# A change to a kernel

A Trainium2 kernel in Tile for eight cores. Each change is traced through the code before it is run; then its result is given, and at the end why.

## The inputs

From the reference program:

~~~python
D_MODEL = 1024
BATCH = 1
SEQ = 512
DEPTH = 2
DEC_BATCH = 1
DEC_SEQ = 512
PAST_LEN = 128
N_META = 16
GRID_W = 64
Q_BLOCK = 128
RMS_EPS = 1e-6
ROPE_THETA = 10000.0
MLA_HEADS = 4
MLA_Q_RANK = 384
MLA_KV_RANK = 256
MLA_NOPE = 128
MLA_ROPE = 64
MLA_V = 128
MLA_QK = MLA_NOPE + MLA_ROPE
CONV_DIM = D_MODEL // 2
CONV_WIDTH = 3
IN0_SPLITS = (MLA_Q_RANK, MLA_KV_RANK, MLA_ROPE, CONV_DIM, CONV_DIM, CONV_DIM)
IN0_DIM = MLA_Q_RANK + MLA_KV_RANK + MLA_ROPE + 3 * CONV_DIM
MIX0_DIM = MLA_HEADS * MLA_V + CONV_DIM
GQA_Q_HEADS = 8
GQA_KV_HEADS = 2
GQA_GROUP = GQA_Q_HEADS // GQA_KV_HEADS
GQA_HEAD_DIM = 128
AXIAL_DIM = GQA_HEAD_DIM // 2
IN1_DIM = (GQA_Q_HEADS + 2 * GQA_KV_HEADS) * GQA_HEAD_DIM
MIX1_DIM = GQA_Q_HEADS * GQA_HEAD_DIM
FFN_HIDDEN = ((8 * D_MODEL + 3 * 256 - 1) // (3 * 256)) * 256
N_EVEN = (DEPTH + 1) // 2
N_ODD = DEPTH // 2
kernel_name = 'hybrid_mla_conv_gqa_axial_encoder'
_drawn_inputs = setup_float32
def setup_float32(seed: int = 0) -> dict:
    key = jax.random.key(0)
    ks = jax.random.split(key, 22)
    def dense(k, shape, fan_in):
        return jax.random.normal(k, shape, jnp.float32) * fan_in ** -0.5
    def gain(k, shape):
        return 1.0 + 0.02 * jax.random.normal(k, shape, jnp.float32)
    return {
        'x_prompt': jax.random.normal(ks[0], (BATCH, SEQ, D_MODEL), jnp.float32),
        'x_sample': jax.random.normal(ks[1], (DEC_BATCH, DEC_SEQ, D_MODEL), jnp.float32),
        'meta_tokens': jax.random.normal(ks[2], (N_META, D_MODEL), jnp.float32),
        'mix_norm_g': gain(ks[3], (DEPTH, D_MODEL)),
        'ffn_norm_g': gain(ks[4], (DEPTH, D_MODEL)),
        'mla_w_in': dense(ks[5], (N_EVEN, D_MODEL, IN0_DIM), D_MODEL),
        'mla_q_a_g': gain(ks[6], (N_EVEN, MLA_Q_RANK)),
        'mla_kv_a_g': gain(ks[7], (N_EVEN, MLA_KV_RANK)),
        'mla_w_uq': dense(ks[8], (N_EVEN, MLA_Q_RANK, MLA_HEADS * MLA_QK), MLA_Q_RANK),
        'mla_w_ukv': dense(ks[9], (N_EVEN, MLA_KV_RANK, MLA_HEADS * (MLA_NOPE + MLA_V)), MLA_KV_RANK),
        'mla_q_g': gain(ks[10], (N_EVEN, MLA_QK)),
        'mla_k_g': gain(ks[11], (N_EVEN, MLA_QK)),
        'conv_w': dense(ks[12], (N_EVEN, CONV_WIDTH, CONV_DIM), CONV_WIDTH),
        'even_w_out': dense(ks[13], (N_EVEN, MIX0_DIM, D_MODEL), MIX0_DIM),
        'gqa_w_qkv': dense(ks[14], (N_ODD, D_MODEL, IN1_DIM), D_MODEL),
        'gqa_q_g': gain(ks[15], (N_ODD, GQA_HEAD_DIM)),
        'gqa_k_g': gain(ks[16], (N_ODD, GQA_HEAD_DIM)),
        'odd_w_out': dense(ks[17], (N_ODD, MIX1_DIM, D_MODEL), MIX1_DIM),
        'ffn_w1': dense(ks[18], (DEPTH, D_MODEL, FFN_HIDDEN), D_MODEL),
        'ffn_w3': dense(ks[19], (DEPTH, D_MODEL, FFN_HIDDEN), D_MODEL),
        'ffn_w2': dense(ks[20], (DEPTH, FFN_HIDDEN, D_MODEL), FFN_HIDDEN),
    }
def setup_float32(seed=0):
    import zlib
    import numpy as np
    out = dict(_drawn_inputs(seed))
    spreads = {}
    factors = {'ffn_norm_g': 3.177,
     'mla_q_a_g': 8.0,
     'mla_kv_a_g': 8.0,
     'mla_q_g': 8.0,
     'mla_k_g': 8.0,
     'gqa_q_g': 24.251,
     'gqa_k_g': 23.796}
    for name, (base, spread) in spreads.items():
        noise = np.random.default_rng([zlib.crc32(name.encode()), seed]).standard_normal(out[name].shape)
        drawn = base * np.exp(spread * noise) if base else spread * noise
        out[name] = jnp.asarray(drawn.astype(out[name].dtype))
    for name, factor in factors.items():
        out[name] = (out[name] * factor).astype(out[name].dtype)
    return out
def setup_inputs():
    return {k: jnp.asarray(v).astype(jnp.bfloat16) for k, v in setup_float32(0).items()}
~~~

## The kernel

This version passes the check below. Parts that the changes do not touch are left out, as marked.

~~~python
import numpy as np
import ml_dtypes
from concourse import mybir, bass
from concourse.libnrt import PhysicalAddress, get_dma_mask_from_physical, logical_to_physical_core_id
BF = mybir.dt.bfloat16
F16 = mybir.dt.float16
F32 = mybir.dt.float32
ACT = mybir.ActivationFunctionType
ALU = mybir.AluOpType
AX = mybir.AxisListType
POOL = mybir.EngineType.Pool
EPS = 1e-6
SQ = 0.25
NW = 9
GROUP = [list(range(8))]
ALL = ("core_a", "core_b", "hbm")
def input_shard_spec():
    return {
        "x_prompt": (None, ALL, None),
        "x_sample": (None, ALL, None),
        "meta_tokens": (ALL, None),
        "ffn_w1": (None, None, "hbm"),
        "ffn_w3": (None, None, "hbm"),
        "ffn_w2": (None, "hbm", None),
    }
def _tables():
    def freqs(dim):
        return (np.float32(10000.0) ** (-np.arange(0, dim, 2, dtype=np.float32) / np.float32(dim))).astype(np.float32)
# ... lines 29 to 33 left out
    for c in range(8):
        pos = np.concatenate([16 + 64 * c + np.arange(64), 2 * c + np.arange(2)]).astype(np.float32)
        a0 = fr[:, None] * pos[None, :]
# ... lines 37 to 42 left out
        out[c, :, 3] = np.sin(a1) * sign[:, None]
    return out.reshape(8, 128, 4 * 66)
def _consts():
    ident = np.eye(128, dtype=np.float32)
    perm = np.zeros((128, 128), np.float32)
    for i in range(128):
        perm[(i // 64) * 64 + (i % 64 + 32) % 64, i] = 1.0
    return np.concatenate([ident, perm], axis=1)
def pair_send(tc, cc, out_ap, in_ap, sem):
    n = 0
    for arm in tc.SwitchCoreId([POOL], n=128):
        ph = logical_to_physical_core_id(arm.logical ^ 1, 0, trn_type="TRN2")
        pa = PhysicalAddress.from_phys(ph)
        mask = get_dma_mask_from_physical(arm.pa.phys, ph)
        n = bin(mask).count("1")
        cc.remote_dma(out_ap, in_ap, remote_sem=sem, pid=pa.pnc, routing_id=pa.rid, dma_engine_mask=mask)
    return n
def kernel(tc, ins, outs):
    nc = tc.nc
    nc.scalar.preload_act_table_set("natural_log_exp_and_others")
    with (
        tc.sbuf_pool(name="one", bufs=1) as one,
        tc.sbuf_pool(name="wp", bufs=1) as wp,
        tc.sbuf_pool(name="tmp", bufs=2) as tmp,
        tc.psum_pool(name="ps", bufs=1) as ps,
    ):
        Kernel(tc, nc, ins, outs, one, wp, tmp, ps).run()
class Kernel:
    def __init__(self, tc, nc, ins, outs, one, wp, tmp, ps):
        self.tc, self.nc, self.ins, self.outs = tc, nc, ins, outs
        self.one, self.wp, self.tmp, self.ps = one, wp, tmp, ps
        self.wdma = []
        self.flip = 0
    def T(self, name, shape, dt, tag=None, bufs=1):
        return self.one.tile(shape, dt, name=name, tag=tag or name, bufs=bufs)
    def B(self, shape, dt, name):
        return self.tmp.tile(shape, dt, name=name, tag="big", bufs=8)
    def S2(self, dt=F32):
        return self.ps.tile([128, 2, 512 if dt == F32 else 1024], dt, name="pS", tag="S", bufs=2)
    def M(self, dt=F32):
        return self.ps.tile([128, 512 if dt == F32 else 1024], dt, name="pM", tag="M", bufs=4)
    def paced(self, ins):
        self.wdma.append(ins)
        if len(self.wdma) > 3:
            self.tc.add_manual_dep(
                ins.ins, self.wdma[-4].ins.name,
                mybir.DependencyInfo(mybir.DependencyClass.Sync, mybir.DependencyReason.DATA), reason="pace",
            )
    def wload(self, name, src, k, width, tag="wc", parts=4):
        bufs = NW if tag == "wc" else 1
        t = self.wp.tile([128, k, width], BF, name=name, tag=tag, bufs=bufs)
        step = (k + parts - 1) // parts
        for a in range(0, k, step):
            b = min(k, a + step)
            self.paced(self.nc.sync.dma_start(out=t[:, a:b, :], in_=src[:, a:b, :]))
        return t
    def wcols(self, name, w2d, c0, c1, **kw):
        v = w2d.rearrange("(k p) n -> p k n", p=128)
        return self.wload(name, v[:, :, c0:c1], w2d.shape[0] // 128, c1 - c0, **kw)
    def load_ffn13(self, l):
        w1, w3 = self.ins["ffn_w1"][l], self.ins["ffn_w3"][l]
        self.w1, self.w3 = [], []
        for i, (a, b) in enumerate([(0, 512), (512, 1024), (1024, 1408)]):
            self.w1.append(self.wcols(f"w1_{l}_{i}", w1, a, b))
            self.w3.append(self.wcols(f"w3_{l}_{i}", w3, a, b))
    def load_ffn2(self, l):
        v = self.ins["ffn_w2"][l].rearrange("(k p) n -> p k n", p=128)
        self.w2 = [self.wload(f"w2_{l}_{i}", v[:, a:b, :], b - a, 1024) for i, (a, b) in enumerate([(0, 4), (4, 8), (8, 11)])]
    def rstd(self, out, ss, n, eps=EPS, mul=1.0):
        self.nc.scalar.activation(out, ss, ACT.Ln, bias=eps / mul ** 2, scale=1.0 / n / mul ** 2)
        self.nc.scalar.activation(out, out, ACT.Exp, scale=-0.5)
    def mm(self, out, lhsT, rhs, start, stop):
        self.nc.tensor.matmul(out, lhsT, rhs, start=bool(start), stop=bool(stop))
    def warm(self, n):
        p = self.M()
        for _ in range(n):
            self.mm(p[:], self.ident, self.fill[:], True, True)
    def run(self):
        nc, tc, ins = self.nc, self.tc, self.ins
        T, B, S2, M, mm = self.T, self.B, self.S2, self.M, self.mm
        V, A, G = nc.vector, nc.scalar, nc.gpsimd
        xs = [T(f"x{s}", [66, 1024], BF, f"al{s}") for s in range(2)]
        ident_b = T("identb", [128, 128], BF)
        c16 = T("c16", [128, 256], F16)
        cb = nc.inline_tensor(np.eye(128, dtype=np.float32).astype(ml_dtypes.bfloat16), name="cident")
        cf = nc.inline_tensor(_consts().astype(np.float16), name="cperm")
        ct = nc.inline_tensor(_tables(), name="ctab")
        rows0, rowsA, rowsB = T("rows0", [16, 128], BF), T("rowsA", [9, 128], BF), T("rowsB", [30, 128], BF)
        nc.sync.dma_start(out=xs[0][0:64, :], in_=ins["x_prompt"][0])
        nc.scalar.dma_start(out=ident_b[:], in_=cb[:, :])
        nc.sync.dma_start(out=xs[1][0:64, :], in_=ins["x_sample"][0])
        for s in range(2):
            nc.scalar.dma_start(out=xs[s][64:66, :], in_=ins["meta_tokens"][:, :])
        nc.gpsimd.dma_start(out=rows0[:], in_=ins["mix_norm_g"].rearrange("l (k p) -> (l k) p", p=128))
        win = ins["mla_w_in"][0]
        wlq = self.wcols("wlq", win, 0, 384, tag="wlq", parts=4)
# ... lines 139 to 151 left out
        nc.gpsimd.dma_start(out=c16[:], in_=cf[:, :])
        pid_g = nc.gpsimd.partition_id()
        tab = T("tab", [128, 4, 66], F32)
        nc.gpsimd.dma_start(out=tab[:].rearrange("p a b -> p (a b)"), in_=ct[bass.ds(pid_g, 1), :, :].rearrange("o p f -> (o p) f"))
        nc.gpsimd.dma_start(out=rowsB[0:16, :], in_=ins["ffn_norm_g"].rearrange("l (k p) -> (l k) p", p=128))
        nc.gpsimd.dma_start(out=rowsB[16:28, :], in_=ins["conv_w"].rearrange("o j (k p) -> (o j k) p", p=128))
        nc.gpsimd.dma_start(out=rowsB[28:29, :], in_=ins["gqa_q_g"][:, :])
        nc.gpsimd.dma_start(out=rowsB[29:30, :], in_=ins["gqa_k_g"][:, :])
        ones = self.ones = T("ones", [128, 128], BF)
        V.memset(ones[:], 1.0)
        omask = T("omask", [128, 2, 128], BF)
        V.memset(omask[:], 0.0)
        for i in range(2):
            V.memset(omask[64 * i:64 * i + 64, i, :], 1.0)
        eone = T("eone", [128, 128], BF)
        V.memset(eone[:], 1.5)
        self.ident = c16[:, 0:128]
        perm = c16[:, 128:256]
        self.fill = T("fill", [128, 512], F16)
        G.memset(self.fill[:], 0.0)
        self.pbuf = [T(f"pbuf{i}", [128, 640], F16) for i in range(3)]
        self.vk = T("vk", [128, 5, 128], F16)
        for t in self.pbuf:
            G.memset(t[:, 528:640], 0.0)
        G.memset(self.vk[:, 4, :], 0.0)
        sndA = T("sndA", [128, 3, 8, 66], F16, "snd1")
        sndB = T("sndB", [64, 2, 8, 66], F16, "snd2")
        rcvA = T("rcvA", [128, 3, 8, 66], F16)
        rcvB = T("rcvB", [64, 2, 8, 66], F16)
        esnd = T("esnd", [128, 32], F32)
        ercv = T("ercv", [128, 8, 32], F32)
        orcv0 = T("orcv0", [128, 8, 66], F16)
        kvrcv = T("kvrcv", [128, 2, 8, 66], F16)
        qrcv = T("qrcv", [128, 2, 8, 64], F16)
        orcv1 = [T(f"orcv1_{i}", [128, 8, 64], F16) for i in range(2)]
        hrcv = [T("hrcv0", [128, 8, 132], F16), T("hrcv1", [128, 8, 128], F16)]
        rrcv = [T("rrcv0", [128, 132], F32), T("rrcv1", [128, 128], F32)]
        prcv0 = [T(f"prcv0_{i}", [128, 4, 132], F16) for i in range(2)]
        cuts = [(0, 256), (256, 512), (512, 768), (768, 1024)]
        prcv1 = [T(f"prcv1_{i}", [128, b - a], F16) for i, (a, b) in enumerate(cuts)]
        frcv = [T(f"frcv{i}", [128, 8, b - a], BF) for i, (a, b) in enumerate(cuts)]
        shared = [rcvA, rcvB, ercv, orcv0, kvrcv, qrcv, *orcv1, *hrcv, *rrcv, *prcv0, *prcv1, *frcv]
        def bc(ap, n):
            return ap.unsqueeze(1).to_broadcast([ap.shape[0], n, ap.shape[-1]])
        def cols(ap, n):
            return ap.rearrange("p (a c) -> p a c", c=n)
        hT = T("hT", [128, 8, 132], F32, "hres", 2)
        hTs = hT[:].rearrange("p k (s c) -> p k s c", s=2)
        with tc.collective(replica_groups=GROUP, shared_outs=[t[:] for t in shared], sems=24) as cc:
            sem = iter(cc.sems)
            def a2a(dst, src, pat):
                s = next(sem)
                i = cc.remote_dma_broadcast_einops(dst, src, remote_sem=s, rearrange=pat)
                return lambda: cc.wait_inc(s, i, acquire=[dst])
            xp = [M(BF)[:].rearrange("p (k c) -> p k c", k=8) for s in range(2)]
            gp0 = M(BF)
            for s in range(2):
                for k in range(8):
                    nc.tensor.transpose(xp[s][:, k, 0:66], xs[s][:, 128 * k:128 * k + 128], ident_b[0:66, 0:66])
                if s == 0:
                    nc.tensor.transpose(gp0[:, 0:16], rows0[:], ident_b[0:16, 0:16])
            gt0 = T("gt0", [128, 16], F32)
            V.tensor_copy(gt0[:], gp0[:, 0:16])
            hi0 = T("hi0", [128, 8, 132], F16, "hn", 3)
            lo0 = T("lo0", [128, 8, 132], F16, "hn", 3)
            sq0 = B([128, 8, 132], BF, "sq0")
            hi0s, lo0s, sq0s = (t[:].rearrange("p k (s c) -> p k s c", s=2) for t in (hi0, lo0, sq0))
            g0b = gt0[:, 0:8].unsqueeze(2).to_broadcast([128, 8, 66])
            for s in range(2):
                V.tensor_tensor(hi0s[:, :, s, :], xp[s][:, :, 0:66], g0b, op=ALU.mult)
                A.activation(sq0s[:, :, s, :], xp[s][:, :, 0:66], ACT.Square)
            f = [B([128, 8, 66], F32, f"f0{s}") for s in range(2)]
            for s in range(2):
                V.tensor_tensor(f[s][:], xp[s][:, :, 0:66], g0b, op=ALU.mult)
                V.tensor_tensor(lo0s[:, :, s, :], f[s][:], hi0s[:, :, s, :], op=ALU.subtract)
                A.copy(hTs[:, :, s, :], xp[s][:, :, 0:66])
            def latent(dst, w, i, m, hx, j, last=2):
                for k in range(8):
                    mm(dst, w[:, k, 128 * i:128 * i + m], hx[:, k, :], i == 0 and j == 0 and k == 0, i == last and j == 1 and k == 7)
# ... lines 231 to 250 left out
            def split(src, nt, g0, name):
                gb = gA[:, g0:g0 + nt].unsqueeze(2).to_broadcast([128, nt, 132])
                hi, lo = T(f"lhi{name}", [128, nt, 132], F16), T(f"llo{name}", [128, nt, 132], F16)
                fg = B([128, nt, 132], F32, "fg")
                V.tensor_tensor(hi[:], src, gb, op=ALU.mult)
                V.tensor_tensor(fg[:], src, gb, op=ALU.mult)
                V.tensor_tensor(lo[:], fg[:], hi[:], op=ALU.subtract)
                return hi, lo
# ... lines 259 to 263 left out
            def conv(part, z):
                for t in range(4):
                    for k in range(8):
                        mm(z[:, t // 2, 132 * (t % 2):132 * (t % 2) + 132], wconv[part][:, k, 128 * t:128 * t + 128], hi0[:, k, :], k == 0, k == 7)
# ... lines 268 to 301 left out
            A.activation(eq[:], ssx[:, 132:264], ACT.Copy, scale=EPS / 384 * SQ * SQ, bias=0.0)
            def up(dst, w, parts, nk):
                n = 0
                for j in range(2):
                    for k in range(nk):
                        mm(dst, w(k), parts[j][:, k, :], n == 0, n == 2 * nk - 1)
                        n += 1
            def nope(raw, w, parts, nk, c0):
                for h in range(4):
                    up(raw[:, h // 2, 132 * (h % 2):132 * (h % 2) + 132], lambda k: w[:, k, h, c0:c0 + 128], parts, nk)
                return raw
# ... lines 313 to 321 left out
            A.activation(sqn[:], qn[:, :, 0:264], ACT.Square, scale=SQ)
            A.copy(pair(gcs), z0[:, :, 0:264])
            G.tensor_tensor(gcs[:], gcs[:], bc(r02[:], 4), op=ALU.mult)
            pm = M()
            mm(pm[:, 0:264], perm, qrg[:], True, True)
            mm(pm[0:64, 264:396], perm[0:64, 0:64], krg[:], True, True)
            kn = nope(S2(), wkv_h, khl, 2, 0)
            sqkn = B([128, 2, 264], F16, "sqkn")
            A.activation(sqkn[:], kn[:, :, 0:264], ACT.Square, scale=SQ)
            rq, rkn = B([128, 2, 264], F32, "rq"), B([128, 2, 264], F32, "rkn")
            for pr in range(2):
                ssq = M()
                for hh in range(2):
                    c = slice(132 * hh, 132 * hh + 132)
                    mm(ssq[:, c], ones[:], sqn[:, pr, c], True, False)
                    mm(ssq[:, c], omask[:, hh, :], qrs[:, 132 * pr:132 * pr + 132], False, False)
                    mm(ssq[:, c], eone[:], eq[:], False, True)
                self.rstd(rq[:, pr, :], ssq[:, 0:264], 192 * SQ * SQ, EPS * EPS, 192 ** -0.5)
            vn = [M(), M()]
            for h in range(4):
                up(vn[h // 2][:, 132 * (h % 2):132 * (h % 2) + 132], lambda k: wkv_h[:, k, h, 128:256], khl, 2)
            for pr in range(2):
                ssk = M()
                for hh in range(2):
                    c = slice(132 * hh, 132 * hh + 132)
                    mm(ssk[:, c], ones[:], sqkn[:, pr, c], True, False)
                    mm(ssk[:, c], ones[0:64, :], krs[:], False, True)
                self.rstd(rkn[:, pr, :], ssk[:, 0:264], 192 * SQ * SQ)
            rot = T("rotq", [128, 264], F32, "al3")
            rotk = T("rotk", [64, 132], F32)
            t2 = B([128, 264], F32, "t2")
            t2k = B([64, 132], F32, "t2k")
            G.tensor_tensor(cols(rot[:], 66), cols(qrg[:], 66), bc(tab[:, 0, :], 4), op=ALU.mult)
            V.tensor_tensor(cols(t2[:], 66), cols(pm[:, 0:264], 66), bc(tab[:, 1, :], 4), op=ALU.mult)
            G.tensor_tensor(cols(rotk[:], 66), cols(krg[:], 66), bc(tab[0:64, 0, :], 2), op=ALU.mult)
            V.tensor_tensor(cols(t2k[:], 66), cols(pm[0:64, 264:396], 66), bc(tab[0:64, 1, :], 2), op=ALU.mult)
            V.tensor_tensor(rot[:], rot[:], t2[:], op=ALU.add)
            V.tensor_tensor(rotk[:], rotk[:], t2k[:], op=ALU.add)
            flat = lambda t, i: t[:, i].rearrange("p r c -> p (r c)")
            nb = lambda ap: ap.rearrange("p (a c) -> p a c", a=2)
            V.scalar_tensor_tensor(nb(flat(sndA, 0)), qn[:, :, 0:264], gA[:, 5:6], rq[:], op0=ALU.mult, op1=ALU.mult)
            sBq = sndB[:, 0].rearrange("p (pr hh s) c -> p pr hh (s c)", pr=2, hh=2)
            for hh in range(2):
                q = slice(64 * hh, 64 * hh + 64)
                V.tensor_tensor(sBq[:, :, hh, :], nb(rot[q, :]), rq[q, :, 132 * hh:132 * hh + 132], op=ALU.mult)
            for pr in range(2):
                A.copy(flat(sndA, 2)[:, 264 * pr:264 * pr + 264], vn[pr][:, 0:264])
            V.scalar_tensor_tensor(nb(flat(sndA, 1)), kn[:, :, 0:264], gA[:, 7:8], rkn[:], op0=ALU.mult, op1=ALU.mult)
            wA = a2a(rcvA[:], sndA[:], "R p f S c -> S p f R c")
            V.tensor_tensor(sndB[:, 1].rearrange("p (h s) c -> p h (s c)", h=4), bc(rotk[:], 4),
                            rkn[0:64].rearrange("p a (b c) -> p (a b) c", b=2), op=ALU.mult)
            wB = a2a(rcvB[:], sndB[:], "R p f S c -> S p f R c")
            z1 = S2()
            conv(1, z1)
            for b in range(2):
                c4 = cu[:, 2 * b:2 * b + 2]
                z4 = z1[:, b, 0:264].rearrange("p (t s c) -> p t s c", t=2, s=2)
                g4 = gcs[:, 2 * b:2 * b + 2, :].rearrange("p t (s c) -> p t s c", s=2)
                V.tensor_tensor(c4[:, :, :, 1:65], z4[:, :, :, 0:64], g4[:, :, :, 0:64], op=ALU.mult)
                V.tensor_tensor(c4[:, :, :, 67:69], z4[:, :, :, 64:66], g4[:, :, :, 64:66], op=ALU.mult)
            z2 = S2()
            conv(2, z2)
            for b in range(2):
                V.tensor_tensor(gb[:, 2 * b:2 * b + 2, :], cols(z2[:, b, 0:264], 132), bc(r0[:], 2), op=ALU.mult)
            ev = esnd[:].rearrange("p (t s e) -> p t s e", t=4, s=2)
            for e, pos in enumerate((1, 64, 67, 68)):
                G.tensor_copy(ev[:, :, :, e], cu[:, :, :, pos])
            s3 = next(sem)
            i3 = cc.remote_dma_broadcast_einops(ercv[:], esnd[:], remote_sem=s3, repeat="R p f -> S p R f")
            wA()
            wB()
            yc = T("yc", [128, 4, 132], F16)
            def conv_tail():
                cc.wait_inc(s3, i3, acquire=[ercv[:]])
                evp = T("evp", [128, 10, 4, 2, 4], F32, "al2")
                G.memset(evp[:], 0.0)
# ... lines 398 to 415 left out
                g4 = gb[:].rearrange("p t (s c) -> p t s c", s=2)
                jobs.append((V, y4[:, :, :, 0:64], y[:, :, :, 0:64], g4[:, :, :, 0:64], ALU.mult))
                jobs.append((V, y4[:, :, :, 64:66], y[:, :, :, 66:68], g4[:, :, :, 64:66], ALU.mult))
            jobs = []
            def conv_dve(n):
                for _ in range(n):
                    E, o, x0, x1, op = jobs.pop(0)
                    E.tensor_tensor(o, x0, x1, op=op)
            conv_tail()
            for j in [j for j in jobs if j[0] is G]:
                j[0].tensor_tensor(*j[1:4], op=j[4])
            jobs = [j for j in jobs if j[0] is V]
            osnd0 = T("osnd0", [128, 528], F16, "osnd")
            fl = lambda t, i: t[:, i].rearrange("p r c -> p (r c)")
            wo = []
            def out0(last):
                if last:
                    wo.append(a2a(orcv0[:], osnd0[:].rearrange("p (s c) -> p s c", s=8), "R p S c -> S p R c"))
            self.attention("a0", [(fl(rcvA, 0), fl(rcvA, 1)), (fl(rcvB, 0), fl(rcvB, 1))], fl(rcvA, 2), 528, osnd0, 5, lambda g: out0(True), {1: lambda: conv_dve(2), 2: lambda: conv_dve(1), 3: lambda: conv_dve(2)})
            h1 = T("h1", [128, 8, 132], F32, "hres", 2)
            hg = T("hg0", [128, 8, 132], F16, "hn", 3)
            sqh = B([128, 8, 132], BF, "sqh")
            pj = [M(), M(), M()]
            where = lambda o: pj[o // 3][:, 132 * (o % 3):132 * (o % 3) + 132]
            for k in range(4, 8):
                for o in range(8):
                    mm(where(o), wout0[o // 4][:, k, 128 * (o % 4):128 * (o % 4) + 128], yc[:, k - 4, :], k == 4 and o % 3 == 0, False)
            wo[0]()
            for o0, o1 in ((0, 3), (3, 6), (6, 8)):
                for o in range(o0, o1):
                    for h in range(4):
                        mm(where(o), wout0[o // 4][:, h, 128 * (o % 4):128 * (o % 4) + 128], fl2(orcv0, h), False, h == 3 and o == o1 - 1)
                pv = cols(pj[o0 // 3][:, 0:132 * (o1 - o0)], 132)
                self.land(h1, hT[:, o0:o1, :], pv, hg, sqh, gB[:, 0:8], o0, o1, 132)
            w2 = self.w2
            g = self.ffn_hidden(cc, sem, hg, sqh, hrcv[0], rrcv[0], 132)
            psnd = [T(f"psnd0_{i}", [128, 4, 132], F16, f"al{i + 2}") for i in range(2)]
            waits = []
            for half in range(2):
# ... lines 455 to 459 left out
                i5 = pair_send(tc, cc, prcv0[half][:], psnd[half][:], s5)
                waits.append((s5, i5, prcv0[half]))
            wqkv = [self.wcols(f"wqkv{i}", ins["gqa_w_qkv"][0], 512 * i, 512 * i + 512) for i in (2, 0, 1)]
            wout1 = [self.wcols(f"wo1_{i}", ins["odd_w_out"][0], 512 * i, 512 * i + 512) for i in range(2)]
# ... lines 464 to 468 left out
            for half in range(2):
                s5, i5, pr = waits[half]
                cc.wait_inc(s5, i5, acquire=[pr[:]])
                sl = slice(4 * half, 4 * half + 4)
                G.tensor_tensor(h1[:, sl, :], h1[:, sl, :], pr[:], op=ALU.add)
# ... lines 474 to 486 left out
            kv6 = kvsnd[:].rearrange("p f (v j s) c -> p f j v (s c)", v=2, j=2)
            def head_a(raw, n, cw, grow):
                gq = B([128, 512], F16, "hg1")
                A.activation(gq[:, 0:n], raw, ACT.Copy, scale=gB[:, grow:grow + 1])
                sq = B([128, 512], F16, "hs1")
                A.activation(sq[:, 0:n], raw, ACT.Square, scale=SQ)
                a = B([128, 512], F32, "ha1")
                G.tensor_tensor(cols(a[:, 0:n], cw), cols(gq[:, 0:n], cw), bc(tab[:, 2, 0:cw], n // cw), op=ALU.mult)
                return gq, sq, a
            def head_b(h, n, cw, mul, out, shape):
                gq, sq, a = h
                pp = S2()
                mm(pp[:, 0, 0:n], perm, gq[:, 0:n], True, True)
                mm(pp[:, 1, 0:n], ones[:], sq[:, 0:n], True, False)
                ne = n // (2 * cw)
                for i in range(ne):
                    mm(pp[:, 1, 2 * cw * i:2 * cw * (i + 1)], ones[:], e1q[:, :, 0:cw], False, i == ne - 1)
                r = B([128, 512], F32, "hr1")
                self.rstd(r[:, 0:n], pp[:, 1, 0:n], 128 * SQ * SQ, EPS * EPS, mul)
                b = B([128, 512], F32, "hb1")
                V.tensor_tensor(cols(b[:, 0:n], cw), cols(pp[:, 0, 0:n], cw), bc(tab[:, 3, 0:cw], n // cw), op=ALU.mult)
                V.tensor_tensor(a[:, 0:n], a[:, 0:n], b[:, 0:n], op=ALU.add)
                shp = lambda ap: ap.rearrange(shape[0], **shape[1])
                V.tensor_tensor(out, shp(a[:, 0:n]), shp(r[:, 0:n]), op=ALU.mult)
            E = mybir.EngineType
            with tc.manual_schedule(engines={E.PE, E.DVE, E.Activation}):
                qraw = [M(), M()]
                qs = ("p (j a x) -> p j a x", dict(j=2, a=2))
                for i, k in [(i, k) for k in range(8) for i in range(4)]:
                    mm(qraw[0][:, 128 * i:128 * i + 128], wqkv[1][:, k, 128 * i:128 * i + 128], hqs[:, k, :, 0:64], k == 0 and i == 0, k == 7 and i == 3)
                h = [head_a(qraw[0][:], 512, 64, 28)]
                ssx = M()
                for k in range(8):
                    mm(ssx[:, 0:132], ones[:], sqb[:, k, :], k == 0, k == 7)
                A.activation(e1[:], ssx[:, 0:132], ACT.Copy, scale=EPS / 1024 * SQ * SQ, bias=0.0)
                self.rstd(r1[:], ssx[:, 0:132], 1024)
                for i in range(4):
                    for k in range(8):
                        mm(qraw[1][:, 128 * i:128 * i + 128], wqkv[2][:, k, 128 * i:128 * i + 128], hqs[:, k, :, 0:64], k == 0, k == 7)
                head_b(h[0], 512, 64, 128 ** -0.5, q5[:, 0], qs)
                h.append(head_a(qraw[1][:], 512, 64, 28))
                kv = [M(), M()]
                for i in range(4):
                    for k in range(8):
                        mm(kv[i // 2][:, 132 * (i % 2):132 * (i % 2) + 132], wqkv[0][:, k, 128 * i:128 * i + 128], hq[:, k, :], k == 0, k == 7)
                    if i == 1:
                        h.append(head_a(kv[0][:, 0:264], 264, 66, 29))
                head_b(h[1], 512, 64, 128 ** -0.5, q5[:, 1], qs)
                V.tensor_tensor(kv6[:, 1, 0], cols(kv[1][:, 0:264], 132), bc(r1[:], 2), op=ALU.mult)
                head_b(h[2], 264, 66, 1.0, kv6[:, 0, 0], ("p (v x) -> p v x", dict(v=2)))
                A.copy(kv6[:, 0, 1], kv6[:, 0, 0])
                self.warm(16)
            G.tensor_copy(kv6[:, 1, 1], kv6[:, 1, 0])
            wq = a2a(qrcv[:], qsnd[:], "R p f S c -> S p f R c")
            wkv = a2a(kvrcv[:], kvsnd[:], "R p f S c -> S p f R c")
            wq()
            wkv()
            osnd1 = T("osnd1", [128, 2, 512], F16, "osnd")
            wo = []
            def out1(gi):
                wo.append(a2a(orcv1[gi][:], osnd1[:, gi].rearrange("p (s c) -> p s c", s=8), "R p S c -> S p R c"))
            self.attention("a1", [(qrcv[:].rearrange("p f r c -> p (f r c)"), fl(kvrcv, 0))], fl(kvrcv, 1), 1024,
                           osnd1[:].rearrange("p a b -> p (a b)"), 4, out1, {})
            h2 = T("h2", [128, 8, 128], F32, "hres", 2)
            hf = T("hf", [128, 8, 128], F16, "hn", 3)
            sqf = B([128, 8, 128], BF, "sqf")
            h1v = h1b[:].rearrange("p k (s c) -> p k s c", s=2)
            pj = [M(), M(), M(), M()]
# ... lines 555 to 570 left out
            def down(which, i):
                a, b = cuts[i]
                p = M()
                for j in range(11):
                    mm(p[:, 0:b - a], g[which][:, j, :], self.w2[j // 4][:, j % 4, a:b], j == 0, which == "P" and j == 10)
                if which == "P":
                    ps = T(f"psnd1_{i}", [128, b - a], F16)
                    A.copy(ps[:], p[:, 0:b - a])
                    s9 = next(sem)
                    i9 = pair_send(tc, cc, prcv1[i][:], ps[:], s9)
                    waits1[i] = (s9, i9)
                else:
                    n = (b - a) // 128
                    for k in range(n):
                        for m, part in enumerate((hi, lo)):
                            mm(p[:, 128 * k:128 * k + 128], part[:, a // 128 + k, :], self.ident, False, m == 1 and k == n - 1)
                    cc.wait_inc(*waits1[i], acquire=[prcv1[i][:]])
                    fs = T(f"fsnd{i}", [128, b - a], BF)
                    V.tensor_tensor(fs[:], p[:, 0:b - a], prcv1[i][:], op=ALU.add)
                    s10 = next(sem)
                    i10 = cc.remote_dma_broadcast_einops(frcv[i][:], fs[:], remote_sem=s10, repeat="R p f -> S p R f")
                    stores.append((i, s10, i10))
            waits1, stores = {}, []
            for which, i in (("P", 0), ("P", 1), ("O", 0), ("P", 2), ("O", 1), ("P", 3), ("O", 2), ("O", 3)):
                down(which, i)
            for i, s10, i10 in stores:
                a, b = cuts[i]
                cc.wait_inc(s10, i10, acquire=[frcv[i][:]])
                for s in range(2):
                    o = self.outs[s][0].rearrange("(r t) n -> t r n", r=8)
                    (nc.sync, nc.scalar)[s].dma_start(out=o[:, :, a:b], in_=frcv[i][64 * s:64 * s + 64])
    def land(self, h, res, pv, hg, sq, gain, o0, o1, N):
        nc = self.nc
        hv = h[:, o0:o1, :]
        if len(pv.shape) == 4:
            nc.vector.tensor_tensor(hv.rearrange("p o (s c) -> p o s c", s=2), res, pv, op=ALU.add)
        else:
            nc.vector.tensor_tensor(hv, res, pv, op=ALU.add)
        nc.vector.tensor_tensor(hg[:, o0:o1, :], hv, gain[:, o0:o1].unsqueeze(2).to_broadcast([128, o1 - o0, N]), op=ALU.mult)
        nc.scalar.activation(sq[:, o0:o1, :], hv, ACT.Square)
    def ffn_hidden(self, cc, sem, hg, sq, hr, rr, N):
        nc, mm = self.nc, self.mm
        s1, s2 = next(sem), next(sem)
        i1 = pair_send(self.tc, cc, hr[:], hg[:], s1)
        groups = [(0, 3), (3, 6), (6, 9), (9, 11)] if N > 128 else [(0, 4), (4, 8), (8, 11)]
        gs = {who: self.T(f"g{who}_{N}", [128, 11, N], F16, f"g{who}") for who in "OP"}
        r = {"O": self.T(f"rO_{N}", [128, N], F32, "rO"), "P": rr}
        src = {"O": hg, "P": hr}
        for gi, (a, b) in enumerate(groups):
            for who in ("OP" if gi == 0 else "PO"):
                if gi == 0 and who == "P":
                    cc.wait_inc(s1, i1, acquire=[hr[:]])
                    cc.wait_inc(s2, i2, acquire=[rr[:]])
                p = [self.M(), self.M()]
                n = (b - a) * N
# ... lines 626 to 644 left out
        self.tc.add_manual_dep(pl.ins, si.ins.name, mybir.DependencyInfo(mybir.DependencyClass.NoSync, mybir.DependencyReason.DATA),
                               reason="table")
        return gs
    def ffn_tiles(self, p, b, half, g, w2):
        for i in range(2):
            c = 512 * half + 256 * b + 128 * i
            for j in range(11):
                self.mm(p[:, 132 * i:132 * i + 132], w2[j // 4][:, j % 4, c:c + 128], g[:, j, :], j == 0, j == 10)
    def attention(self, name, qk, vT, nq, osnd, per, done, hooks):
        nc, mm = self.nc, self.mm
        V, A = nc.vector, nc.scalar
        vk = self.vk
# ... lines 657 to 659 left out
        def scores(t):
            n = width(t)
            S = self.S2()
            for j in range(2):
                for i, (q, k) in enumerate(qk):
                    mm(S[0:n, j, 0:264], q[:, 128 * t:128 * t + n], k[:, 264 * j:264 * j + 264], i == 0, i == len(qk) - 1)
            st[t] = S
        def maxes(t):
            n = width(t)
            S = st[t]
            m = self.tmp.tile([128, 4], F32, name="st", tag="st", bufs=6)
            V.tensor_reduce(m[0:n, 1:2], S[0:n, :, 0:264], axis=AX.XY, op=ALU.max, negate=True)
            st[t] = (S, m)
        def exps(t):
            n = width(t)
            S, m = st[t]
            Pt = self.pbuf[t % 3]
            A.activation(Pt[0:n, 0:528].rearrange("p (a b) -> p a b", a=2), S[0:n, :, 0:264], ACT.Exp, bias=m[0:n, 1:2],
                         accum_out=m[0:n, 2:3])
            st[t] = (m, Pt)
        def norm(t):
            n = width(t)
            m, Pt = st[t]
            V.reciprocal(m[0:n, 3:4], m[0:n, 2:3])
            V.tensor_scalar(Pt[0:n, 0:528], Pt[0:n, 0:528], m[0:n, 3:4], None, op0=ALU.mult)
        def transp(t):
            n = width(t)
            m, Pt = st[t]
            tp = self.M(F16)
            for kt in range(5):
                nc.tensor.transpose(tp[:, 128 * kt:128 * kt + n], Pt[0:n, 128 * kt:128 * kt + 128], self.ident[0:n, 0:n])
            st[t] = tp
        def copy(t):
            n = width(t)
            tp = st[t][:].rearrange("p (k q) -> p k q", k=8)
            pT = self.B([128, 5, 128], F16, "pT")
            A.copy(pT[:, :, 0:n], tp[:, 0:5, 0:n])
            st[t] = pT
        def values(t):
            n = width(t)
            pT = st.pop(t)
            b, o0 = t // 4, 128 * (t % 4)
            if b not in op:
                op[b] = self.M()
            for kt in range(5):
                mm(op[b][:, o0:o0 + n], vk[:, kt, :], pT[:, kt, 0:n], kt == 0, kt == 4)
            if t % 4 == 3 or t == nt - 1:
                A.copy(osnd[:, 512 * b:512 * b + o0 + n], op[b][:, 0:o0 + n])
            if t % per == per - 1 or t == nt - 1:
                done(t // per)
        E = mybir.EngineType
        with self.tc.manual_schedule(engines={E.PE, E.DVE, E.Activation}):
            scores(0)
            scores(1)
            maxes(0)
            exps(0)
            vp = self.M(F16)
            for t in range(5):
                n = 128 if t < 4 else 16
                nc.tensor.transpose(vp[0:n, 128 * t:128 * t + 128], vT[:, 128 * t:128 * t + n], self.ident)
            maxes(1)
            A.copy(vk[:, 0:4, :], vp[:, 0:512].rearrange("p (k q) -> p k q", k=4))
            A.copy(vk[0:16, 4, :], vp[0:16, 512:640])
            exps(1)
            self.warm(8)
            for t in range(nt):
                norm(t)
                if t + 2 < nt:
                    scores(t + 2)
                transp(t)
                if t > 0:
                    copy(t - 1)
                if t + 2 < nt:
                    maxes(t + 2)
# ... lines 734 to 736 left out
                if t in hooks:
                    hooks[t]()
            copy(nt - 1)
            values(nt - 1)
def fl2(t, h):
    return t[:, 2 * h:2 * h + 2, :].rearrange("p r c -> p (r c)")
~~~

## The check

Each version is built for the chip and then run in the instruction-level simulator with its race detector on. The run must end, and the outputs must be finite and agree with the reference within bounds. A version can fail by a data race, a semaphore race, a deadlock, NaN or inf, wrong values, a read of memory that it has not written, or a refusal by the build. The simulator fills memory that was never written with NaN and refuses most reads of bytes that still belong to an earlier tile. Tile gives a tile its slot at its first write; tiles of one tag take their slots in the order in which the code first writes them, while other ready work may be reordered; a deadlock over slots is found when the kernel is built.

## Change 1, to the kernel above

~~~diff
--- before.py
+++ after.py
@@ -56,6 +56,16 @@
         mask = get_dma_mask_from_physical(arm.pa.phys, ph)
         n = bin(mask).count("1")
         cc.remote_dma(out_ap, in_ap, remote_sem=sem, pid=pa.pnc, routing_id=pa.rid, dma_engine_mask=mask)
+    return n
+def root_send(tc, cc, out, in_ap, sem):
+    n = 0
+    for arm in tc.SwitchCoreId([POOL], n=128):
+        r = arm.logical % 8
+        ph = logical_to_physical_core_id(arm.logical - r, 0, trn_type="TRN2")
+        pa = PhysicalAddress.from_phys(ph)
+        mask = get_dma_mask_from_physical(arm.pa.phys, ph)
+        n = bin(mask).count("1")
+        cc.remote_dma(out[:, r, :], in_ap, remote_sem=sem, pid=pa.pnc, routing_id=pa.rid, dma_engine_mask=mask)
     return n
 def kernel(tc, ins, outs):
     nc = tc.nc
@@ -116,7 +126,7 @@
     def warm(self, n):
         p = self.M()
         for _ in range(n):
-            self.mm(p[:], self.ident, self.fill[:], True, True)
+            self.mm(p[:], self.ones[:], self.fill[:], True, True)
     def run(self):
         nc, tc, ins = self.nc, self.tc, self.ins
         T, B, S2, M, mm = self.T, self.B, self.S2, self.M, self.mm
@@ -158,7 +168,9 @@
         nc.gpsimd.dma_start(out=rowsB[28:29, :], in_=ins["gqa_q_g"][:, :])
         nc.gpsimd.dma_start(out=rowsB[29:30, :], in_=ins["gqa_k_g"][:, :])
         ones = self.ones = T("ones", [128, 128], BF)
+        self.fill = T("fill", [128, 512], BF)
         V.memset(ones[:], 1.0)
+        V.memset(self.fill[:], 0.0)
         omask = T("omask", [128, 2, 128], BF)
         V.memset(omask[:], 0.0)
         for i in range(2):
@@ -167,8 +179,6 @@
         V.memset(eone[:], 1.5)
         self.ident = c16[:, 0:128]
         perm = c16[:, 128:256]
-        self.fill = T("fill", [128, 512], F16)
-        G.memset(self.fill[:], 0.0)
         self.pbuf = [T(f"pbuf{i}", [128, 640], F16) for i in range(3)]
         self.vk = T("vk", [128, 5, 128], F16)
         for t in self.pbuf:
@@ -203,13 +213,19 @@
                 s = next(sem)
                 i = cc.remote_dma_broadcast_einops(dst, src, remote_sem=s, rearrange=pat)
                 return lambda: cc.wait_inc(s, i, acquire=[dst])
+            wp = M()
             xp = [M(BF)[:].rearrange("p (k c) -> p k c", k=8) for s in range(2)]
             gp0 = M(BF)
-            for s in range(2):
-                for k in range(8):
-                    nc.tensor.transpose(xp[s][:, k, 0:66], xs[s][:, 128 * k:128 * k + 128], ident_b[0:66, 0:66])
-                if s == 0:
-                    nc.tensor.transpose(gp0[:, 0:16], rows0[:], ident_b[0:16, 0:16])
+            with tc.manual_schedule(engines={mybir.EngineType.PE}):
+                for n in (6, 1, 2):
+                    for _ in range(n):
+                        mm(wp[:], ones[:], self.fill[:], True, True)
+                    if n == 6 or n == 1:
+                        s = 0 if n == 6 else 1
+                        for k in range(8):
+                            nc.tensor.transpose(xp[s][:, k, 0:66], xs[s][:, 128 * k:128 * k + 128], ident_b[0:66, 0:66])
+                        if s == 0:
+                            nc.tensor.transpose(gp0[:, 0:16], rows0[:], ident_b[0:16, 0:16])
             gt0 = T("gt0", [128, 16], F32)
             V.tensor_copy(gt0[:], gp0[:, 0:16])
             hi0 = T("hi0", [128, 8, 132], F16, "hn", 3)
@@ -337,9 +353,6 @@
                     mm(ssq[:, c], omask[:, hh, :], qrs[:, 132 * pr:132 * pr + 132], False, False)
                     mm(ssq[:, c], eone[:], eq[:], False, True)
                 self.rstd(rq[:, pr, :], ssq[:, 0:264], 192 * SQ * SQ, EPS * EPS, 192 ** -0.5)
-            vn = [M(), M()]
-            for h in range(4):
-                up(vn[h // 2][:, 132 * (h % 2):132 * (h % 2) + 132], lambda k: wkv_h[:, k, h, 128:256], khl, 2)
             for pr in range(2):
                 ssk = M()
                 for hh in range(2):
@@ -347,6 +360,9 @@
                     mm(ssk[:, c], ones[:], sqkn[:, pr, c], True, False)
                     mm(ssk[:, c], ones[0:64, :], krs[:], False, True)
                 self.rstd(rkn[:, pr, :], ssk[:, 0:264], 192 * SQ * SQ)
+            vn = [M(), M()]
+            for h in range(4):
+                up(vn[h // 2][:, 132 * (h % 2):132 * (h % 2) + 132], lambda k: wkv_h[:, k, h, 128:256], khl, 2)
             rot = T("rotq", [128, 264], F32, "al3")
             rotk = T("rotk", [64, 132], F32)
             t2 = B([128, 264], F32, "t2")
@@ -366,10 +382,11 @@
                 V.tensor_tensor(sBq[:, :, hh, :], nb(rot[q, :]), rq[q, :, 132 * hh:132 * hh + 132], op=ALU.mult)
             for pr in range(2):
                 A.copy(flat(sndA, 2)[:, 264 * pr:264 * pr + 264], vn[pr][:, 0:264])
-            V.scalar_tensor_tensor(nb(flat(sndA, 1)), kn[:, :, 0:264], gA[:, 7:8], rkn[:], op0=ALU.mult, op1=ALU.mult)
+            for pr in range(2):
+                c = slice(264 * pr, 264 * pr + 264)
+                V.scalar_tensor_tensor(flat(sndA, 1)[:, c], kn[:, pr, 0:264], gA[:, 7:8], rkn[:, pr, :], op0=ALU.mult, op1=ALU.mult)
+                V.tensor_tensor(cols(flat(sndB, 1)[:, c], 132), bc(rotk[:], 2), cols(rkn[0:64, pr, :], 132), op=ALU.mult)
             wA = a2a(rcvA[:], sndA[:], "R p f S c -> S p f R c")
-            V.tensor_tensor(sndB[:, 1].rearrange("p (h s) c -> p h (s c)", h=4), bc(rotk[:], 4),
-                            rkn[0:64].rearrange("p a (b c) -> p (a b) c", b=2), op=ALU.mult)
             wB = a2a(rcvB[:], sndB[:], "R p f S c -> S p f R c")
             z1 = S2()
             conv(1, z1)
@@ -431,7 +448,7 @@
             def out0(last):
                 if last:
                     wo.append(a2a(orcv0[:], osnd0[:].rearrange("p (s c) -> p s c", s=8), "R p S c -> S p R c"))
-            self.attention("a0", [(fl(rcvA, 0), fl(rcvA, 1)), (fl(rcvB, 0), fl(rcvB, 1))], fl(rcvA, 2), 528, osnd0, 5, lambda g: out0(True), {1: lambda: conv_dve(2), 2: lambda: conv_dve(1), 3: lambda: conv_dve(2)})
+            self.attention("a0", [(fl(rcvA, 0), fl(rcvA, 1)), (fl(rcvB, 0), fl(rcvB, 1))], fl(rcvA, 2), 528, osnd0, 5, lambda g: out0(True), {1: lambda: conv_dve(2), 3: lambda: conv_dve(3)})
             h1 = T("h1", [128, 8, 132], F32, "hres", 2)
             hg = T("hg0", [128, 8, 132], F16, "hn", 3)
             sqh = B([128, 8, 132], BF, "sqh")
@@ -510,37 +527,37 @@
                 V.tensor_tensor(out, shp(a[:, 0:n]), shp(r[:, 0:n]), op=ALU.mult)
             E = mybir.EngineType
             with tc.manual_schedule(engines={E.PE, E.DVE, E.Activation}):
-                qraw = [M(), M()]
-                qs = ("p (j a x) -> p j a x", dict(j=2, a=2))
-                for i, k in [(i, k) for k in range(8) for i in range(4)]:
-                    mm(qraw[0][:, 128 * i:128 * i + 128], wqkv[1][:, k, 128 * i:128 * i + 128], hqs[:, k, :, 0:64], k == 0 and i == 0, k == 7 and i == 3)
-                h = [head_a(qraw[0][:], 512, 64, 28)]
+                kv = [M(), M()]
+                for x in range(2):
+                    for k in range(8):
+                        for i in range(2):
+                            mm(kv[x][:, 132 * i:132 * i + 132], wqkv[0][:, k, 256 * x + 128 * i:256 * x + 128 * i + 128], hq[:, k, :],
+                               k == 0 and i == 0, k == 7 and i == 1)
+                units = [(head_a(kv[0][:, 0:264], 264, 66, 29), 264, 66, 1.0, kv6[:, 0, 0], ("p (v x) -> p v x", dict(v=2)))]
                 ssx = M()
                 for k in range(8):
                     mm(ssx[:, 0:132], ones[:], sqb[:, k, :], k == 0, k == 7)
                 A.activation(e1[:], ssx[:, 0:132], ACT.Copy, scale=EPS / 1024 * SQ * SQ, bias=0.0)
                 self.rstd(r1[:], ssx[:, 0:132], 1024)
-                for i in range(4):
-                    for k in range(8):
-                        mm(qraw[1][:, 128 * i:128 * i + 128], wqkv[2][:, k, 128 * i:128 * i + 128], hqs[:, k, :, 0:64], k == 0, k == 7)
-                head_b(h[0], 512, 64, 128 ** -0.5, q5[:, 0], qs)
-                h.append(head_a(qraw[1][:], 512, 64, 28))
-                kv = [M(), M()]
-                for i in range(4):
-                    for k in range(8):
-                        mm(kv[i // 2][:, 132 * (i % 2):132 * (i % 2) + 132], wqkv[0][:, k, 128 * i:128 * i + 128], hq[:, k, :], k == 0, k == 7)
-                    if i == 1:
-                        h.append(head_a(kv[0][:, 0:264], 264, 66, 29))
-                head_b(h[1], 512, 64, 128 ** -0.5, q5[:, 1], qs)
-                V.tensor_tensor(kv6[:, 1, 0], cols(kv[1][:, 0:264], 132), bc(r1[:], 2), op=ALU.mult)
-                head_b(h[2], 264, 66, 1.0, kv6[:, 0, 0], ("p (v x) -> p v x", dict(v=2)))
-                A.copy(kv6[:, 0, 1], kv6[:, 0, 0])
-                self.warm(16)
+                for u in range(4):
+                    v, j = u // 2, u % 2
+                    raw = M()
+                    for a in range(2):
+                        for k in range(8):
+                            mm(raw[:, 128 * a:128 * a + 128], wqkv[1 + v][:, k, 256 * j + 128 * a:256 * j + 128 * a + 128], hqs[:, k, :, 0:64], k == 0, k == 7)
+                    if u == 0:
+                        V.tensor_tensor(kv6[:, 1, 0], cols(kv[1][:, 0:264], 132), bc(r1[:], 2), op=ALU.mult)
+                    head_b(*units[u])
+                    units.append((head_a(raw[:, 0:256], 256, 64, 28), 256, 64, 128 ** -0.5, q5[:, v, j], ("p (a x) -> p a x", dict(a=2))))
+                self.warm(5)
+                head_b(*units[4])
+                self.warm(18)
+            G.tensor_copy(kv6[:, 0, 1], kv6[:, 0, 0])
             G.tensor_copy(kv6[:, 1, 1], kv6[:, 1, 0])
+            wkv = a2a(kvrcv[:], kvsnd[:], "R p f S c -> S p f R c")
             wq = a2a(qrcv[:], qsnd[:], "R p f S c -> S p f R c")
-            wkv = a2a(kvrcv[:], kvsnd[:], "R p f S c -> S p f R c")
+            wkv()
             wq()
-            wkv()
             osnd1 = T("osnd1", [128, 2, 512], F16, "osnd")
             wo = []
             def out1(gi):
@@ -588,17 +605,19 @@
                     fs = T(f"fsnd{i}", [128, b - a], BF)
                     V.tensor_tensor(fs[:], p[:, 0:b - a], prcv1[i][:], op=ALU.add)
                     s10 = next(sem)
-                    i10 = cc.remote_dma_broadcast_einops(frcv[i][:], fs[:], remote_sem=s10, repeat="R p f -> S p R f")
+                    i10 = 8 * root_send(tc, cc, frcv[i], fs[:], s10)
                     stores.append((i, s10, i10))
             waits1, stores = {}, []
             for which, i in (("P", 0), ("P", 1), ("O", 0), ("P", 2), ("O", 1), ("P", 3), ("O", 2), ("O", 3)):
                 down(which, i)
-            for i, s10, i10 in stores:
-                a, b = cuts[i]
-                cc.wait_inc(s10, i10, acquire=[frcv[i][:]])
-                for s in range(2):
-                    o = self.outs[s][0].rearrange("(r t) n -> t r n", r=8)
-                    (nc.sync, nc.scalar)[s].dma_start(out=o[:, :, a:b], in_=frcv[i][64 * s:64 * s + 64])
+            pid_s = nc.partition_id(engines=[mybir.EngineType.SP, mybir.EngineType.Pool])
+            with tc.If(pid_s == 0):
+                for i, s10, i10 in stores:
+                    a, b = cuts[i]
+                    cc.wait_inc(s10, i10, acquire=[frcv[i][:]])
+                    for s in range(2):
+                        o = self.outs[s][0].rearrange("(r t) n -> t r n", r=8)
+                        nc.sync.dma_start(out=o[:, :, a:b], in_=frcv[i][64 * s:64 * s + 64])
     def land(self, h, res, pv, hg, sq, gain, o0, o1, N):
         nc = self.nc
         hv = h[:, o0:o1, :]
@@ -718,10 +737,10 @@
                 n = 128 if t < 4 else 16
                 nc.tensor.transpose(vp[0:n, 128 * t:128 * t + 128], vT[:, 128 * t:128 * t + n], self.ident)
             maxes(1)
-            A.copy(vk[:, 0:4, :], vp[:, 0:512].rearrange("p (k q) -> p k q", k=4))
-            A.copy(vk[0:16, 4, :], vp[0:16, 512:640])
             exps(1)
-            self.warm(8)
+            V.tensor_copy(vk[:, 0:4, :], vp[:, 0:512].rearrange("p (k q) -> p k q", k=4))
+            V.tensor_copy(vk[0:16, 4, :], vp[0:16, 512:640])
+            self.warm(3)
             for t in range(nt):
                 norm(t)
                 if t + 2 < nt:
~~~

### Trace

1. Hunks, in order.
- `root_send` is new: a Pool switch per core, with `out[:, r, :]` sent to core `arm.logical - r`.
- `warm` takes `self.ones` as the stationary operand.
- `fill` becomes BF, with a V memset before `omask`.
- The opening transposes gain `wp = M()` (tag "M", 4 slots) and a PE manual schedule.
- `vn` moves behind `ssk` (tag "M").
- The `sndA` 1 and `sndB` 1 products are split per `pr`, and `wA` now follows both.
- The hooks become 2 at t=1 and 3 at t=3.
- The head section is reordered: kv first, then four 256-column `raw` tiles (tags "M", "S", "big").
- `kv6[:, 0, 1]` is copied by G, and `wkv` is sent before `wq`.
- The final broadcast becomes a gather to core 0, with waits and stores under `tc.If`.
- In attention, the `vk` copies move from A to V after `exps(1)`, and the warm count becomes 3.

2. Who writes `ones` and `fill` before the first read? `V.memset(ones[:], 1.0)` and `V.memset(self.fill[:], 0.0)` stand before the collective, and all 128x128 and 128x512 elements are covered. The matmul is BF by BF, output `p[:]` [128, 512] F32, exactly one 2 KiB bank. `self.ones` is set long before the first `warm`. Closed by the two memsets.

3. Opening banks. Does "M" run out? First writes come as `wp`, `xp[0]`, `gp0`, `xp[1]`: four tiles for four slots. PE order is six matmuls into `wp`, eight transposes, the `rows0` transpose, one matmul, eight transposes, two matmuls. Every `wp` matmul has start set and one engine writes it; nothing reads `wp`. A transpose target [128, 8, 128] BF is 2 KiB, one bank. The loop leaves `s` and `n` rebound, but later printed uses rebind them. A fifth "M" tile can take the slot of `wp` or `gp0` (read by the `gt0` copy) without waiting on anything later on PE.

4. `vn` moved. "M" order is now `pm`, `ssq`, `ssq`, `ssk`, `ssk`, `vn`, `vn`. The fifth tile needs a slot: `ssq` for pr=0 is freed by `self.rstd(rq...)`, which needs only PE work already issued. `vn[0]` and `vn[1]` can take slots of the second `ssq` and first `ssk`, both read by `rstd`. `pm` waits for `t2` and `t2k`, whose inputs do not depend on `vn`. No cycle follows.

5. Split products. For pr=1, `c` is 264:528 of `flat(sndA, 1)`, which has 8*66 = 528 columns; `kn[:, 1, 0:264]` and `rkn[:, 1, :]` have 264. For `sndB`, all three operands become [64, 2, 132]. Heads 2pr and 2pr+1 land where the `(h s)` form put them. One PSUM tensor input, `kn`, with `rkn` in SBUF, is legal for VectorE. `wA` follows the last write of `sndA`, `wB` that of `sndB`. This closes on the shapes.

6. Hooks. The counts were 2+1+2 = 5 and are now 2+3 = 5, so `jobs.pop(0)` takes the same number. With nq = 528 there are five query tiles, so t=3 exists. `yc` is read only after the attention call.

7. kv accumulation. For x=0, k=0, i=0 start clears the bank's bits; i=1, k=0 has start false and meets clear bits in columns 132:264, so it overwrites. The Trainium skill's PSUM page describes just this: first_mm only on the first matmul in a bank, disjoint columns after. At k=3 both accumulate; the last is k=7, i=1. For `raw`, a=0 finishes all k before a=1 starts with its own clear, which touches bits and not data. Closed.

8. Slots in the head section. "M": `kv[0]`, `kv[1]`, `ssx`, `raw0`; `raw1` needs `kv[0]`, read by the two A activations of the first `head_a`, already earlier on A. `raw2` can take the slot of `ssx`, read by `e1` and `rstd`. `raw3` can take that of `kv[1]`, read by V at u=0 before `head_b(*units[0])`. The first `warm` may reuse `raw0`, read in u=0.
"big" (8): unit 0 takes three, `r1` one, `head_b` two, unit 1 three, total nine; `r1` ends with the V product at u=0. At u=1 `hr1` and `hb1` need two: unit 0's `hg1` and `hs1` end with matmuls and the G product, before unit 0's last V op. No needed release sits later on a manual queue. Earlier "big" tiles such as `sqb` end at the `ssx` matmuls, although some allocations are among lines left out.

9. Shapes. `head_b` with n=256, cw=64 gives ne=2, columns 0:128 and 128:256, each with two streams of 64. With n=264, cw=66, ne=2 and columns 0:132 and 132:264. `q5[:, v, j]` takes (a, x) with x=128; the former `q5[:, 0]` took (j, a, x) in that order, and weight column 256j+128a agrees. `e1` and `r1` are written before `head_b(*units[0])` and the V product with `r1`.

10. `G.tensor_copy(kv6[:, 0, 1], ...)` reads and writes SBUF, legal for GpSimd. `wkv` follows both copies. Swapping the two sends alters `next(sem)` alike on all cores, and each wait keeps its own semaphore.

11. Attention. V runs `maxes(1)` and then the `vk` copies; A runs `exps(1)`, which needs `maxes(1)` only. The copies wait on `vp` transposes issued before `warm(3)`. Rows 16:128 of `vk[:, 4]` keep the G zeros. `values(0)` follows the copies by tile dependence. PSUM F16 reads on VectorE are allowed, as the Trainium skill's PSUM page states.

12. Gather. Core r writes `frcv[i][:, r, :]`, [128, 256], from `fs`; eight disjoint slots cover the tile, so core 0 has what the broadcast gave it. Does the wait match? `i10 = 8 * root_send(...)` uses n of the last arm only, whereas masks run over routes with r from 0 to 7, including core 0 to itself. If counts differed, the wait would be early or endless. The printed lines do not give the mask function's counts, and the Trainium skill does not say; this remains a risk.

13. The `If`. `pid_s` exists on SP and Pool; stores moved wholly to `nc.sync`. On cores 1 to 7 no increments arrive on these semaphores and no wait is made. `wait_inc` with `acquire` orders remote writes before stores. Core 0's own sends stand ahead of the block in code. Cores 1 to 7 store nothing; whether outputs are taken from core 0 alone is not shown.

14. Weighing. No traced step yields a certain fault. The riskiest access is the store from `frcv[i]` on core 0, closed by `cc.wait_inc(s10, i10, acquire=[frcv[i][:]])` provided that every sender's mask has equal count. An unequal count would most likely hang; unwritten outputs elsewhere come next. The forecast is that the version passes.

Verdict before the run: it passes the check (chance of passing: 68 in 100).

### Result

The version deadlocked.

~~~text
concourse.bass_interp.DeadlockException: Deadlock detected!
 Core 0 deadlocked waiting for Sem117 (collective_16_88), sem=96 is_ge 128 in instruction I-13096
 Core 0 deadlocked waiting for Sem97 (barrier_Pool_Activation_PE_DVE_SP_release), sem=0 is_ge 1 in instruction I-8871
~~~

## Trying a fix

Step 12 named this risk. Core 0's Sem117 wants `8 * root_send(...)` = 128, so the last arm's `n` is 16, yet all senders bring 96. Their masks have unequal bit counts. The repair must announce the sum over the eight senders to core 0. The Sem97 barrier wait is likely only its consequence.

~~~diff
--- before.py
+++ after.py
@@ -65,5 +65,6 @@
         pa = PhysicalAddress.from_phys(ph)
         mask = get_dma_mask_from_physical(arm.pa.phys, ph)
-        n = bin(mask).count("1")
+        if arm.logical < 8:
+            n += bin(mask).count("1")
         cc.remote_dma(out[:, r, :], in_ap, remote_sem=sem, pid=pa.pnc, routing_id=pa.rid, dma_engine_mask=mask)
     return n
@@ -606,5 +607,5 @@
                     V.tensor_tensor(fs[:], p[:, 0:b - a], prcv1[i][:], op=ALU.add)
                     s10 = next(sem)
-                    i10 = 8 * root_send(tc, cc, frcv[i], fs[:], s10)
+                    i10 = root_send(tc, cc, frcv[i], fs[:], s10)
                     stores.append((i, s10, i10))
             waits1, stores = {}, []
~~~

`root_send` now adds the mask counts of arms 0 to 7, which are the eight senders of core 0's group, so each of the four gather waits should ask for the 96 that arrives. The sum assumes that the checked cores are logical 0 to 7; another chip with other masks would need its own sum. A fault in the `If` or in the outputs of cores 1 to 7 may have been hidden, but the first run named only core 0. Chance of passing: 83 in 100.

The patched version passed the check.

The run confirms that four gather waits on the sum over arms 0 to 7 can all be met; it was not run on a chip. That the senders' masks have unequal bit counts is more than the message shows: 96 against 128 says only that the eight masks together hold fewer bits than eight times the last arm's. With `n=128` the last arm is none of the eight senders, and no single count is printed. The patch cures the fault in the checked setting, adds no order and keeps the gather. The sum serves a group of other logical cores only if its masks add up alike, which nothing printed shows. No other printed place multiplies a last arm's count; `pair_send` returns it for one sender.

## Why change 1 failed

A wait for at least a count passes only if the increments that arrive reach it, and each sender's share follows the mask of its own route. In `root_send`, `n = bin(mask).count("1")` is overwritten in every arm, so the factor 8 multiplied one route's count.

Before the change, the broadcast call itself returned the count to announce, so no mask was counted for these waits.

`cc.wait_inc(s10, i10, acquire=[frcv[i][:]])` itself holds nothing; the stores that read `frcv[i]` wait for the count.

The rule is settled for the wait. The code shows the product of 8 and one arm's count, and the message shows that it is 128 where 96 arrives; the counts of the single masks are not printed. The simulator ran the program, so it built. On a chip an unreachable count would hang too (not run); the Trainium skill's page on debugging hangs names unsatisfiable semaphore waits as a cause.

The trace in hindsight. The forecast was wrong. Step 12 found the place and asked the right question, "Does the wait match?", noted that `n` comes from the last arm only, and then left the matter as "a risk", while step 14 rested the pass on "provided that every sender's mask has equal count". Nothing printed gives that equality. The code gave reason to doubt it: `mask` is computed from `arm.pa.phys` and `ph` in each arm, and the eight routes differ, the one with `r` = 0 being core 0 to itself. In `pair_send`, one sender's increments are waited for and every arm goes to `arm.logical ^ 1`, so one count can serve if the pair routes are alike; multiplying it by 8 over eight unlike routes is the new assumption.

Step 13 is right that `wait_inc` with `acquire` orders the remote writes before the stores, but that could not show that the count would be reached. Its "no wait is made" for cores 1 to 7 is too strong: the join of the `If` pads the arm that announced less up to the larger count, and at the end of the kernel every announced count is waited for. That did not cause the failure. Step 14's guess that unequal counts would hang was right. Its second worry, outputs left unwritten on cores 1 to 7, also stands in the patched version and did no harm in the check.

To carry over. When several cores send to one and one wait counts them all, add up the increments per sender from each route's own mask; one arm's count times the number of senders is only right if the senders' masks are known to add up to that product.
